# A change to a kernel

A Trainium2 kernel in raw Bass. Each change is traced through the code before it is run; then its result is given, and at the end why.

## The inputs

From the reference program:

~~~python
D_MODEL = 1024
BATCH = 1
SEQ = 1024
DEPTH = 1
DEC_BATCH = 8
DEC_SEQ = 1
PAST_LEN = 256
PAGE_SIZE = 128
SSM_INNER = 2 * D_MODEL
SSM_HEAD_DIM = 64
SSM_HEADS = SSM_INNER // SSM_HEAD_DIM
SSM_GROUPS = 4
SSM_STATE = 128
SSM_CONV = 4
SSM_CHUNK = 128
SSM_GN = SSM_GROUPS * SSM_STATE
SSM_CONV_DIM = SSM_INNER + 2 * SSM_GN
ATTN_HEAD_DIM = 64
ATTN_HEADS = D_MODEL // ATTN_HEAD_DIM
ATTN_KV_HEADS = 4
ATTN_WIDTH = ATTN_HEADS * ATTN_HEAD_DIM
IDX_HEADS = 4
IDX_DIM = 64
IDX_WEIGHT_SCALE = IDX_HEADS ** -0.5 * IDX_DIM ** -0.5
TOPK_MAX = 256
Q_BLOCK = 128
ROPE_THETA = 10000.0
FFN_HIDDEN = ((8 * D_MODEL + 3 * 256 - 1) // (3 * 256)) * 256
NORM_EPS = 1e-6
IN_SPLITS = (SSM_INNER, SSM_INNER, SSM_GN, SSM_GN, SSM_HEADS,
             ATTN_WIDTH, ATTN_KV_HEADS * ATTN_HEAD_DIM, ATTN_KV_HEADS * ATTN_HEAD_DIM,
             IDX_HEADS * IDX_DIM, IDX_DIM, IDX_HEADS, D_MODEL, D_MODEL)
IN_DIM = sum(IN_SPLITS)
kernel_name = 'ssd_dsa_gated_hybrid_step'
~~~

The reference program's inputs, by name, type and shape:

~~~text
x_prompt: float32 [1, 1024, 1024]
x_sample: float32 [8, 1, 1024]
cache_k: float32 [1, 20, 128, 4, 64]
cache_v: float32 [1, 20, 128, 4, 64]
cache_kidx: float32 [1, 20, 128, 64]
state_conv: float32 [1, 8, 3, 3072]
state_ssm: float32 [1, 8, 32, 64, 128]
page_table: int32 [8, 2]
c_prompt: float32 [1, 1024]
c_sample: float32 [8, 1024]
w_ada: float32 [1, 1024, 6144]
b_ada: float32 [1, 6144]
norm1_g: float32 [1, 1024]
w_in: float32 [1, 1024, 9060]
conv_w: float32 [1, 4, 3072]
conv_b: float32 [1, 3072]
dt_bias: float32 [1, 32]
a_log: float32 [1, 32]
d_skip: float32 [1, 32]
ssm_norm_g: float32 [1, 2048]
w_proj_ssm: float32 [1, 2048, 1024]
w_proj_attn: float32 [1, 1024, 1024]
w_out: float32 [1, 1024, 1024]
norm2_g: float32 [1, 1024]
w_ffn_in: float32 [1, 1024, 5632]
w_ffn_out: float32 [1, 2816, 1024]
final_g: float32 [1024]
~~~

## The kernel

This version passes the check below. Parts that the changes do not touch are left out, as marked.

~~~python
from contextlib import ExitStack
import concourse.bass as bass
from concourse import mybir
F32 = mybir.dt.float32
F32R = mybir.dt.float32r
I32 = mybir.dt.int32
BF16 = mybir.dt.bfloat16
ALU = mybir.AluOpType
ACT = mybir.ActivationFunctionType
AX = mybir.AxisListType
P = 128
D = 1024
SEQ, DEC = 1024, 8
NT = SEQ + DEC
TT = SEQ // P
KB = D // P
TC, CW = 3, NT // 3
EPS = 1e-6
INNER, HEADS, HD, GROUPS, NST, CONV = 2048, 32, 64, 4, 128, 4
GW = INNER // GROUPS
GH = HEADS // GROUPS
XBC = INNER + 2 * GROUPS * NST
AH, KVH = 16, 4
# ... lines 24 to 37 left out
SLAB = 2048
ADA_FIRST = 8
RING = 3
# ... lines 41 to 44 left out
def weight_slabs(A):
    slabs, span = [], {}
# ... lines 47 to 53 left out
        span[name][1] = len(slabs)
# ... lines 55 to 74 left out
def ring_landed(K, n):
    return K.landed[n % RING], 16 * sum(len(K.slabs[m]) for m in range(n % RING, n + 1, RING))
def ring_load(K, eng, stage, used):
    first, last = K.span[stage]
# ... lines 79 to 82 left out
def slab_of(K, n, k=KB):
    return K.ring[:, n % RING, :].rearrange("p (k n) -> p k n", k=k)
def first_norm(K, hT, source):
    nc, A, ps = K.nc, K.A, K.ps
    first, last = K.span["ada"]
    n_slabs = last - first
    SUMS, VECS, MODT, TURNS = 0, 2, 3, 4
    with ExitStack() as ctx:
        def sb(name, shape):
            return ctx.enter_context(nc.sbuf_tensor(name, shape, F32))
# ... lines 93 to 223 left out
        def _(pe):
            tr = nc.tensor.transpose
# ... lines 226 to 269 left out
def project(K, hT, T):
    nc, A, ps = K.nc, K.A, K.ps
    first, last = K.span["qkv"]
    n_slabs = last - first
    SMALL, QI, KK, V, Q0 = 0, 1, 2, 3, 4
    with ExitStack() as ctx:
        def sb(name, shape):
            return ctx.enter_context(nc.sbuf_tensor(name, shape, F32))
        stg = sb("stg", [P, 2, 9, 256])
        rot = sb("rot", [P, 2, 9, 256])
        tmp = sb("tmp", [P, 2, 256])
        gemm, out_of_ps = K.sem("qkv_in_psum"), K.sem("qkv_rows")
        t_a, t_b, rotated = K.sem("rope_cos_part"), K.sem("rope_sin_part"), K.sem("roped_tiles")
        dtT_ps, kept = K.sem("dtT_in_psum"), K.sem("sample_rows_kept")
# ... lines 284 to 288 left out
        def turns(s):
            r, lo, hi = rot[:, s % 2], slice(0, HD), slice(HD, P)
# ... lines 291 to 299 left out
            return [(lambda t, j=j: r[:, t, P * j:P * j + P], P,
                     [(full, T.qiT[:, j, :] if s == QI else T.qT[:, 2 * (s - Q0) + j, 0:SEQ])]) for j in range(2)]
        units = [(s, src, w, dst, h) for s in range(n_slabs) for src, w, dst in turns(s) for h in range(2)]
        units_before = [sum(1 for u in units if u[0] < s) for s in range(n_slabs + 1)]
        @block.sync
# ... lines 305 to 310 stand in the diff
            pool.wait_ge(rotated, roped_before[SMALL + 1])
# ... lines 312 to 324 left out
        def _(act):
            def rows(s):
                for t in range(9):
# ... lines 328 to 331 left out
                    dst = T.v[0:r, t, :] if s == V else stg[0:r, s % 2, t, 0:n]
# ... lines 333 to 428 left out
def select(K, hT, T):
    nc, A, ps = K.nc, K.A, K.ps
    first, last = K.span["gates"]
    with ExitStack() as ctx:
        def sb(name, shape):
            return ctx.enter_context(nc.sbuf_tensor(name, shape, F32))
# ... lines 435 to 445 left out
        gemm, sig_done, sig_out = K.sem("gate_sums"), K.sem("gate_sigmoids"), [K.store_sem(f"gate_out{i}") for i in range(2)]
# ... lines 447 to 625 left out
def attend(K, T):
    nc, A, ps = K.nc, K.A, K.ps
    with ExitStack() as ctx:
        def sb(name, shape):
            return ctx.enter_context(nc.sbuf_tensor(name, shape, F32))
# ... lines 631 to 643 left out
        bc_ps, y_scaled = K.sem("inv_spread_in_psum"), K.sem("y_scaled")
# ... lines 645 to 659 left out
        def _(pool):
            half = AH // 2
# ... lines 662 to 702 left out
        def _(pe):
            def qk_unit(n):
# ... lines 705 to 710 left out
                at, parts = chunks(i)
# ... lines 712 to 850 left out
def attend_samples(K, T):
    nc, A, ps = K.nc, K.A, K.ps
    KP = 2
    with ExitStack() as ctx:
        def sb(name, shape, dt=F32):
            return ctx.enter_context(nc.sbuf_tensor(name, shape, dt))
# ... lines 857 to 899 left out
        def _(pe):
            tr, mm = nc.tensor.transpose, nc.tensor.matmul
# ... lines 902 to 1043 left out
def steps(K, S):
    nc, A, ps = K.nc, K.A, K.ps
    NC = TT * HEADS
    W = NC + DEC
    with ExitStack() as ctx:
        def sb(name, shape):
            return ctx.enter_context(nc.sbuf_tensor(name, shape, F32))
        u, e, z, t, p = (sb("dt_" + n, [P, W]) for n in "uezts")
        a_row, a_col = sb("a_row", [P, HEADS]), sb("a_col", [HEADS, 1])
        head_x = sb("head_x", [HEADS, INNER])
        spread = sb("spread", [HEADS, 17])
        mod = sb("mod3", [P, 4 * D])
# ... lines 1056 to 1061 stand in the diff
        head_in, step = K.sem("head_in"), K.sem("dt_step")
        arg_ready, exp_done, a_done = K.sem("dt_arg"), K.sem("dt_exp"), K.sem("a_exp")
# ... lines 1064 to 1067 left out
        def _(sp):
# ... lines 1069 to 1071 left out
            for s in K.finished:
                sp.sem_clear(s)
# ... lines 1074 to 1079 left out
        def _(act):
            nc.scalar.activation(a_row[:], K.heads_row[:, 1, :], ACT.Exp).then_inc(a_done, 1)
# ... lines 1082 to 1087 stand in the diff
            for bank, dst in ((0, S.e_acs[:].rearrange("p c h -> p (c h)")), (1, S.d_end[:].rearrange("p c h -> p (c h)")),
                              (2, S.c_dec[:].rearrange("p c h -> p (c h)"))):
                nc.scalar.activation(dst, ps[:, bank, 0:NC], ACT.Exp).then_inc(decays, 1)
            for b in range(4):
                r, bank = P if b % 2 == 0 else DEC, 4 + 2 * (b % 2)
                act.wait_ge(gate_ps, b + 1)
# ... lines 1094 to 1103 stand in the diff
            pe.wait_ge(who_done, 4)
# ... lines 1105 to 1136 left out
        def _(dve):
            n = [0]
            v = nc.vector
            def link(ins):
# ... lines 1141 to 1146 stand in the diff
                v.tensor_tensor(who[:], who[:], K.ident[:, 32 * q:32 * q + 9], ALU.add).then_inc(who_done, 1)
            link(v.memset(u[:, NC:W], 0.0))
            link(v.tensor_tensor(u[:, 0:NC].rearrange("p (c h) -> p c h", h=HEADS), K.dt_raw[:],
                                 K.heads_row[:, 0, :].unsqueeze(1).to_broadcast([P, TT, HEADS]), ALU.add))
            link(v.tensor_scalar(u[0:HEADS, NC:W], K.dtT_raw[:], K.heads_col[:, 0:1], None, ALU.add))
# ... lines 1152 to 1164 left out
            dt3 = u[:, 0:NC].rearrange("p (c h) -> p c h", h=HEADS)
            link(v.tensor_copy(S.dt[:], dt3))
            link(v.tensor_scalar(a_row[:], a_row[:], -1.0, None, ALU.mult))
            v.tensor_tensor(S.dta[:], dt3, a_row[:].unsqueeze(1).to_broadcast([P, TT, HEADS]), ALU.mult).then_inc(dta_done, 1)
            link(v.tensor_scalar(a_col[:], a_col[:], -1.0, None, ALU.mult))
# ... lines 1170 to 1175 stand in the diff
            dve.wait_ge(modT_step, 1)
# ... lines 1177 to 1179 left out
            v.tensor_tensor(sc, sc, K.vecs[:, 128:136].unsqueeze(2).to_broadcast([P, KB, 9]), ALU.mult)
            dve.wait_ge(spread_ps, 1)
# ... lines 1182 to 1190 stand in the diff
    NPRE, NPOST = 4, 3
    with ExitStack() as ctx:
        def sb(name, shape):
            return ctx.enter_context(nc.sbuf_tensor(name, shape, F32))
        pre = sb("pre", [P, NPRE, PW])
        post = sb("post", [P, NPOST, SEQ])
# ... lines 1197 to 1216 stand in the diff
        post_done, tails = K.sem("post_done"), K.sem("tails_kept")
        post_out = [K.store_sem(f"post_stored{i}") for i in range(NPOST)]
        z_out = [K.store_sem(f"z_stored{i}") for i in range(2)]
        st_in, st_used = K.store_sem("conv_state_in"), K.sem("conv_state_turned")
        rows_ps, rows_done, rows_out = K.sem("tail_rows_in_psum"), K.sem("tail_rows_done"), K.store_sem("tail_rows_stored")
        cs_sum, cs_done = K.sem("sample_conv_sum"), K.sem("sample_conv_done")
        diag, bc_ps, bc_used = K.sem("bc_diag_done"), K.sem("bc_in_psum"), K.sem("bc_used")
        s_in, s_dec, s_new, s_out = K.store_sem("states_in"), K.sem("states_decayed"), K.sem("states_new"), K.store_sem("states_stored")
        sstep, ysq_done, yss_ps, yroot, yrooted = (K.sem(n) for n in (
            "sample_ssm_step", "ysq_done", "ysq_summed", "yroot_arg", "yroot_done"))
        old_out = K.store_sem("old_conv_rows_stored")
        block = ctx.enter_context(nc.Block())
        blocks = [("z", 0, j) for j in range(4)]
# ... lines 1230 to 1239 stand in the diff
        def states(g, q, name):
            heads = A[name][0, 4 * q:4 * q + 4, GH * g:GH * g + GH]
            return heads.rearrange("b h p n -> b (h p) n").rearrange("b (k q) n -> q b k n", q=P)
        @block.sync
        def _(sp):
            def load_slab(n):
                for place, src in K.slabs[n]:
                    sp.dma_start(place(K.ring[:, n % RING, :]), src).then_inc(K.landed[n % RING], 16)
# ... lines 1248 to 1252 left out
            def load_states(h):
                for b in range(4):
                    sp.dma_start(stt[:, b], states(h // 2, h % 2, "state_ssm")[:, b]).then_inc(s_in, 16)
# ... lines 1256 to 1263 left out
            def conv_rows(g):
                sp.wait_ge(rows_done, 2 * (g + 1))
                for f in range(FBS):
                    c = P * feature(g, f)
                    sp.dma_start(A["conv_prompt"][0, 0, :, c:c + P], tail_rows[0:3, f, :]).then_inc(rows_out, 16)
                    sp.dma_start(A["conv_sample"][0, :, 2, c:c + P], tail_rows[3:11, f, :]).then_inc(rows_out, 16)
# ... lines 1270 to 1272 left out
            for f in range(FBS):
# ... lines 1274 to 1277 left out
                if f == NPRE - 1:
                    sp.dma_start(A["conv_sample"][0, :, 0:2, :], A["state_conv"][0, :, 1:3, :]).then_inc(old_out, 16)
                    load_conv_rows(0)
# ... lines 1281 to 1290 stand in the diff
                    if u == raw_at[g] + 5:
                        exchange_states(2 * g)
                    if u == raw_at[g] + 10:
                        exchange_states(2 * g + 1)
            sp.wait_ge(s_out, 16 * 8 * GROUPS)
            sp.wait_ge(rows_out, 16 * 2 * FBS * GROUPS)
            sp.wait_ge(old_out, 16)
        @block.gpsimd
        def _(pool):
            v = nc.gpsimd
# ... lines 1301 to 1353 stand in the diff
                    pe.wait_ge(yroot, g)
# ... lines 1355 to 1361 stand in the diff
                pe.wait_ge(tails, FBS * (g + 1))
                for f in range(FBS):
                    t = tr(ps[0:11, 6 + f // 3, P * (f % 3):P * (f % 3) + P], tail[:, f, :], K.ident[:])
                t.then_inc(rows_ps, 1)
            def spread(g, q):
                h = 2 * g + q
                pe.wait_ge(diag, 2 * h + 2)
# ... lines 1369 to 1372 left out
                for k in range(2):
                    mm(ps[:, 6 + k, :], K.ones[:], bc_diag[:, k].rearrange("p b n -> p (b n)"),
                       start=True, stop=True).then_inc(bc_ps, 1)
            def sum_sample_squares(g):
                pe.wait_ge(ysq_done, g + 1)
                for j in range(4):
                    a = mm(ps[:, 5, 0:DEC], K.ones[:], ysq[:, j, :], start=(j == 0), stop=(j == 3))
                a.then_inc(yss_ps, 1)
# ... lines 1381 to 1387 stand in the diff
                    if u == raw_at[g]:
                        raw_rows(g)
                    for q in range(2):
                        if u == spread_at[g][q]:
# ... lines 1392 to 1395 left out
        def _(act):
# ... lines 1397 to 1402 left out
            def keep_z(u):
                i, c = u // TC, u % TC
                b = nth("z", i)
                act.wait_ge(gemm, u + 1)
# ... lines 1407 to 1411 left out
                a.activation(zb[:, b % 2, CW * c:CW * c + w], ps[:, u % 4, 0:w], ACT.Silu).then_inc(z_done, 1)
# ... lines 1413 to 1415 left out
            def keep_x(u):
                i, c = u // TC, u % TC
                q = FBS + nth("x", i)
                act.wait_ge(gemm, u + 1)
                if c == 0:
                    act.wait_ge(conv_done, q - NPRE + 1)
# ... lines 1422 to 1428 stand in the diff
                    silu(first_silu.index(u))
                for (g, f), end in last_unit.items():
                    if u == end + 3:
                        silu(FBS * g + f)
                for g in range(GROUPS):
                    if u == raw_at[g]:
                        act.wait_ge(rows_ps, g + 1)
                        if g:
                            act.wait_ge(rows_out, 16 * 2 * FBS * g)
                        for half in range(2):
                            a.copy(tail_rows[:, 3 * half:3 * half + 3, :].rearrange("p f c -> p (f c)"),
                                   ps[0:11, 6 + half, 0:3 * P]).then_inc(rows_done, 1)
                    if u == raw_at[g] + 1:
                        act.wait_ge(cs_sum, g + 1)
                        a.activation(cx[:], ct[:], ACT.Silu).then_inc(cs_done, 1)
# ... lines 1444 to 1451 left out
        def _(dve):
# ... lines 1453 to 1458 left out
            def convolve(g, f):
# ... lines 1460 to 1471 left out
                v.tensor_copy(tail[:, f, :], src[:, SEQ:PW]).then_inc(tails, 1)
# ... lines 1473 to 1481 left out
            def sample_conv(g):
# ... lines 1483 to 1486 left out
                dve.wait_ge(st_used, g + 1)
                dve.wait_ge(tails, FBS * (g + 1))
                if g:
                    dve.wait_ge(cs_done, g)
                def tap(i):
                    return wg[:, i, :].unsqueeze(2).to_broadcast([P, FBS, DEC])
                old = ps[:, 5, 0:24 * FBS].rearrange("p (f b j) -> p f b j", f=FBS, j=3)
                link(v.tensor_tensor(ct[:], tail[:, :, 3:11], tap(3), ALU.mult), sstep, nss)
                link(v.tensor_tensor(ct[:], ct[:], tap(4), ALU.add), sstep, nss)
                for i in range(3):
                    w8 = tmp[:, 0, 0, 0:FBS * DEC].rearrange("p (f b) -> p f b", f=FBS)
# ... lines 1498 to 1503 left out
            def sample_states(g, q):
                h = 2 * g + q
                hx = S.hx[:, 4 * g:4 * g + 4, :]
                if q == 0:
                    dve.wait_ge(cs_done, g + 1)
# ... lines 1509 to 1533 left out
            def sample_gate(g):
                hx = S.hx[:, 4 * g:4 * g + 4, :]
# ... lines 1536 to 1573 left out
def scan(K, S, W, hT):
    nc, A, ps = K.nc, K.A, K.ps
    N = TT * GROUPS
    NIN, NOUT = SEG_BUFS, 5
    CB_B, SEG, SUM, OFF_Y, Y_T, XT = 0, 1, 3, 4, 5, 7
    CB, BT, SQ = slice(0, P), slice(P, 2 * P), slice(2 * P, 4 * P)
    with ExitStack() as ctx:
        def sb(name, shape):
            return ctx.enter_context(nc.sbuf_tensor(name, shape, F32))
# ... lines 1583 to 1591 left out
        yT = sb("ssm_yT", [P, NOUT, 4, P])
        spreads, logs = sb("ssm_rms", [P, 2, 2 * P]), sb("ssm_log", [P, 2, 2 * P])
# ... lines 1594 to 1603 stand in the diff
        y_read, yd_ps, yo_ps, sp_ps = K.sem("y_read"), K.sem("ydiag_in_psum"), K.sem("yoff_in_psum"), K.sem("state_in_psum")
        yo_done, s_scaled, s_done = K.sem("yoff_done"), K.sem("state_decayed"), K.sem("state_done")
        y_ps, ygated, ysquared, yfolded, ysum_ps, ylog, yinv, ynormed, eps_set = (K.sem(n) for n in (
            "y_in_psum", "y_gated", "y_squared", "y_squares_folded", "y_squares_summed", "y_log", "y_inverse", "y_normed", "eps_set"))
        yT_out = [K.store_sem(f"ssm_yT_stored{i}") for i in range(NOUT)]
        fin_ps, fin_done, fin_out = K.sem("final_in_psum"), K.sem("final_done"), K.store_sem("final_stored")
# ... lines 1610 to 1612 left out
        def head_cols(vec, n):
            c, g = at(n)
# ... lines 1615 to 1620 stand in the diff
                c, g = at(n)
# ... lines 1622 to 1624 left out
            for n in range(N):
                c, g = at(n)
                cols = slice(P * c, P * c + P)
                if n >= NIN:
                    sp.wait_ge(xd_done, n - NIN + 1)
                    sp.wait_ge(sp_ps, n - NIN + 1)
                sp.dma_start(post[:, n % NIN], A["s_post"].rearrange("f p n -> p f n")[:, FBS * g:FBS * g + FBS, cols])\
                    .then_inc(post_in[n % NIN], 16)
                if n >= NIN:
                    sp.wait_ge(ygated, n - NIN + 1)
                sp.dma_start(z[:, n % NIN], A["s_z"].rearrange("f p n -> p f n")[:, 4 * g:4 * g + 4, cols])\
                    .then_inc(z_in[n % NIN], 16)
# ... lines 1637 to 1655 left out
        def _(pool):
            v = nc.gpsimd
            def decay_state(n):
# ... lines 1659 to 1662 left out
                v.tensor_tensor(sh, sh, head_cols(S.c_dec, n), ALU.mult).then_inc(s_scaled, 1)
            def weigh(n):
# ... lines 1665 to 1667 left out
                v.tensor_tensor(by_head(xw[:, n % 2]), by_head(xdt[:, n % 2]), head_cols(S.d_end, n), ALU.mult).then_inc(xw_done, 1)
# ... lines 1669 to 1672 left out
            def load_sums(n):
# ... lines 1674 to 1680 stand in the diff
                load_sums(n)
# ... lines 1682 to 1692 left out
        def _(pe):
            tr, mm = nc.tensor.transpose, nc.tensor.matmul
            def front(n):
                c, g = at(n)
                x = post[:, n % NIN]
                pe.wait_ge(post_in[n % NIN], 16 * (n // NIN + 1))
# ... lines 1699 to 1707 left out
                tr(ps[:, CB_B, BT], x[:, 4], K.ident[:])
                mm(ps[:, CB_B, CB], x[:, 4], x[:, 5], start=True, stop=True).then_inc(cb_ps, 1)
                pe.wait_ge(seg_in[n % NIN], 16 * (n // NIN + 1))
                if n:
                    pe.wait_ge(m_done, n)
# ... lines 1713 to 1719 stand in the diff
            def carried(n):
# ... lines 1721 to 1724 left out
                mm(ps[:, OFF_Y, :], post[:, n % NIN, 5], state[:, g], start=True, stop=True).then_inc(yo_ps, 1)
# ... lines 1726 to 1782 left out
        def _(act):
# ... lines 1784 to 1807 left out
            def skip(n):
                g = at(n)[1]
                act.wait_ge(post_in[n % NIN], 16 * (n // NIN + 1))
                if n >= 2:
                    act.wait_ge(y_read, n - 1)
# ... lines 1813 to 1818 stand in the diff
            keep_b(0)
# ... lines 1820 to 1831 left out
            for g in range(GROUPS):
                act.wait_ge(fin_ps, g + 1)
                a.copy(fin[:, g].rearrange("p k n -> p (k n)"), ps[:, OFF_Y, :]).then_inc(fin_done, 1)
        @block.vector
        def _(dve):
# ... lines 1837 to 1860 left out
            def mask(n):
# ... lines 1862 to 1865 left out
                v.tensor_tensor(m[:, n % 2], ps[:, SEG:SEG + 2, :].rearrange("p a (h l) -> p (a h) l", l=P),
                                cb_b[:, n % 2, CB].unsqueeze(1).to_broadcast([P, GH, P]), ALU.mult).then_inc(m_done, 1)
# ... lines 1868 to 1872 left out
            def advance(n):
                c, g = at(n)
                dve.wait_ge(sp_ps, n + 1)
                if c:
                    dve.wait_ge(s_scaled, n - GROUPS + 1)
# ... lines 1878 to 1883 stand in the diff
                if 1 <= n <= N:
# ... lines 1885 to 1895 left out
def second_slabs(A):
    slabs, span = [], {}
# ... lines 1898 to 1902 left out
        span[name][1] = len(slabs)
# ... lines 1904 to 1917 left out
class SplitRing:
    def __init__(self, K, kept):
        self.nc = K.nc
        self.slabs, self.span = second_slabs(K.A)
        self.raw = K.ring
        self.landed = [kept("raw_slab_landed0"), kept("raw_slab_landed1")]
        self.hi_done, self.split = kept("w_hi_done"), kept("w_split")
    def make_room(self, ctx):
        self.hi = ctx.enter_context(self.nc.sbuf_tensor("w_hi", [P, 2, SLAB], F32R))
        self.lo = ctx.enter_context(self.nc.sbuf_tensor("w_lo", [P, 2, SLAB], F32R))
    def load(self, eng, n):
# ... lines 1929 to 1932 left out
        nk, parts = self.slabs[n]
        for at, src in parts:
            dst = self.raw[:, n % 2, :].rearrange("p (k n) -> p k n", n=256 if nk == KB else 512)
            w = src.shape[2]
            eng.dma_start(dst[:, 0:nk, at:at + w], src).then_inc(self.landed[n % 2], 16)
    def load_stage(self, eng, stage):
        first, last = self.span[stage]
        for n in range(first + 3, last + 3):
            self.load(eng, n)
    def split_slab(self, pool, n, used=None):
# ... lines 1943 to 1948 left out
        raw, hi, lo = (a[:, n % 2, 0:w] for a in (self.raw, self.hi, self.lo))
# ... lines 1950 to 1952 left out
    def split_stage(self, pool, stage, used):
        first, last = self.span[stage]
# ... lines 1955 to 1959 left out
def product(nc, out, terms):
    for i, (ah, al, bh, bl) in enumerate(terms):
        nc.tensor.matmul(out, ah, bl, start=(i == 0), stop=False)
        nc.tensor.matmul(out, ah, bh, start=False, stop=False)
        mm = nc.tensor.matmul(out, al, bh, start=False, stop=(i == len(terms) - 1))
    return mm
def merge(K, W, merged, h_hi, h_lo):
    nc, A, ps = K.nc, K.A, K.ps
    first = W.span["merge"][0]
    PU = KB * TC
    NU = 3 * PU
    with ExitStack() as ctx:
        def sb(name, shape, dt=F32):
            return ctx.enter_context(nc.sbuf_tensor(name, shape, dt))
        raw, part = sb("m_raw", [P, 2, KB, CW]), sb("m_part", [P, 2, CW])
# ... lines 1975 to 1979 left out
        hi, lo = chunk_slots(h_hi, hi4), chunk_slots(h_lo, lo4)
        raw_in, sig_in = [K.sem(f"m_raw_in{i}") for i in range(2)], [K.sem(f"m_sig_in{i}") for i in range(2)]
        hi_done, split = K.sem("m_hi_done"), K.sem("m_split")
        gemm, freed, done = K.sem("m_sums"), K.sem("m_bank_free"), K.sem("merge_added")
# ... lines 1984 to 1986 left out
        def parts(q):
# ... lines 1988 to 2041 left out
        def _(pe):
            for u in range(NU):
# ... lines 2044 to 2051 left out
                wh, wl = W.pair(n)
# ... lines 2053 to 2090 left out
def project_out_and_norm(K, W, merged, x, hi, lo, source):
    nc, A, ps = K.nc, K.A, K.ps
    first = W.span["out"][0]
    shift, scale = K.modT[:, 2, :, :], K.modT[:, 3, :, :]
    LAST = 3 * 9
    with ExitStack() as ctx:
        def sb(name, shape, dt=F32):
            return ctx.enter_context(nc.sbuf_tensor(name, shape, dt))
# ... lines 2099 to 2104 left out
        x_in, gate_in, gemm = K.sem("o_x_in"), K.sem("o_gate_in"), K.sem("o_sums")
# ... lines 2106 to 2153 left out
        def _(pe):
# ... lines 2155 to 2171 left out
            for s in range(4):
                wh, wl = W.pair(first + s)
# ... lines 2174 to 2245 left out
def ffn(K, W, x, h_hi, h_lo):
    nc, A, ps = K.nc, K.A, K.ps
    first = W.span["ffn"][0]
    parts = ffn_parts()
    with ExitStack() as ctx:
        def sb(name, shape, dt=F32):
            return ctx.enter_context(nc.sbuf_tensor(name, shape, dt))
# ... lines 2253 to 2266 left out
        def _(sp):
# ... lines 2268 to 2272 left out
            for t in range(9):
                sp.wait_ge(done, t + 1)
                dst = A["y_prompt"][0, P * t:P * t + P, :] if t < TT else A["y_sample"][:, 0, :]
# ... lines 2276 to 2285 left out
        def _(pe):
            n, i, d = first, 0, 0
            for f0, nf in parts:
                for f in range(nf):
                    pe.wait_ge(W.split, n + 1)
                    wh, wl = W.pair(n)
# ... lines 2292 to 2302 left out
                for h in range(2):
                    pe.wait_ge(W.split, n + 1)
                    wh, wl = W.pair(n)
# ... lines 2306 to 2374 left out
def program(nc, A):
    K = Chip()
    K.nc, K.A = nc, A
    K.slabs, K.span = weight_slabs(A)
# ... lines 2379 to 2387 left out
    with ExitStack() as ctx:
        def sb(name, shape, into=None):
            return (into or ctx).enter_context(nc.sbuf_tensor(name, shape, F32))
        K.lent = []
        kept = lambda name: ctx.enter_context(nc.semaphore(name))
        def lend(name):
            K.lent.append(nc.alloc_semaphore(name=name))
            return K.lent[-1]
        def release(sems):
            for s in reversed(sems):
                nc.release_semaphore(s)
        K.sem = lend
# ... lines 2400 to 2405 left out
        K.store_sem = stores.__getitem__
        K.ps = ctx.enter_context(nc.psum_tensor("ps", [P, 8, 512], F32))
        K.landed = [kept(f"slab_landed{i}") for i in range(RING)]
        K.ident_in, K.const_in = kept("ident_in"), kept("const_in")
        K.ident = sb("ident", [P, P])
        K.vecs = sb("vecs", [P, 152])
        K.modT = sb("modT", [P, 4, KB, 9])
        K.cT = sb("cT", [P, KB, 32])
        K.ysT = sb("ysT", [P, INNER // P, DEC])
        K.ring = sb("ring", [P, RING, SLAB])
        mid = ctx.enter_context(ExitStack())
# ... lines 2417 to 2422 stand in the diff
        with ExitStack() as first:
            K.le, K.gt, K.ones, K.diag_off = (sb(n, [P, P], first) for n in ("le", "gt", "ones", "diag_off"))
            K.heads_row, K.heads_col = sb("heads_row", [P, 3, HEADS], first), sb("heads_col", [HEADS, 3], first)
# ... lines 2426 to 2431 stand in the diff
                T.wi = sb("wi", [P, TT + 1, IH], att)
# ... lines 2433 to 2435 left out
                with ExitStack() as keys:
                    T.kT = sb("kT", [P, KVH, SEQ], keys)
                    T.bias = keys.enter_context(nc.sbuf_tensor("sel_bias", [P, BIAS_AT[TT]], BF16))
                    with ExitStack() as index:
                        T.kiT, T.qiT = sb("kiT", [P, SEQ], index), sb("qiT", [P, 2, SEQ], index)
# ... lines 2441 to 2446 stand in the diff
            K.finished, K.lent = K.lent, []
            with ExitStack() as rec:
# ... lines 2449 to 2472 stand in the diff
        "c_prompt", "c_sample", "w_ada", "b_ada", "norm1_g", "w_in", "conv_w", "conv_b", "dt_bias", "a_log",
        "d_skip", "ssm_norm_g", "w_proj_ssm", "w_proj_attn", "w_out", "norm2_g", "w_ffn_in", "w_ffn_out", "final_g"]
_OUTS = [("y_prompt", (1, SEQ, D)), ("y_sample", (DEC, 1, D)),
         ("k_prompt", (1, 1, SEQ, KVH, HD)), ("v_prompt", (1, 1, SEQ, KVH, HD)), ("kidx_prompt", (1, 1, SEQ, HD)),
         ("conv_prompt", (1, 1, CONV - 1, XBC)), ("ssm_prompt", (1, 1, HEADS, HD, NST)),
         ("k_sample", (1, DEC, 1, KVH, HD)), ("v_sample", (1, DEC, 1, KVH, HD)), ("kidx_sample", (1, DEC, 1, HD)),
         ("conv_sample", (1, DEC, CONV - 1, XBC)), ("ssm_sample", (1, DEC, HEADS, HD, NST))]
def shape_constants():
# ... lines 2481 to 2483 left out
    half = HD // 2
# ... lines 2485 to 2518 left out
~~~

## The check

Each version is built for the chip and then run in the instruction-level simulator with its race detector on. The run must end, and the outputs must be finite and agree with the reference within bounds. A version can fail by a data race, a semaphore race, a deadlock, NaN or inf, wrong values, a read of memory that it has not written, or a refusal by the build. The simulator fills memory that was never written with NaN and refuses most reads of bytes that still belong to an earlier tile.

## Change 1, to the kernel above

~~~diff
--- before.py
+++ after.py
@@ -305,6 +305,8 @@
         def _(sp):
             for dst, name in ((K.cos, "k_cos"), (K.sin, "k_sin")):
                 sp.dma_start(dst[:], A[name]).then_inc(K.const_in, 16)
+            for s in K.finished:
+                sp.sem_clear(s)
             ring_load(K, sp, "qkv", lambda i: (gemm, 9 * i + 9) if i else (dtT_ps, 1))
         @block.gpsimd
         def _(pool):
@@ -1056,6 +1058,7 @@
         who = sb("mod_who", [P, 9])
         mod_bias = sb("mod_bias", [9, 4 * D])
         gate_sb = sb("gate_sb", [P, 4, D])
+        h_rounded = K.sem("h_rounded")
         mod_done, who_done = K.sem("mod_done"), K.sem("mod_who_done")
         mod_in, modT_ps, modT_step = K.sem("mod3_in"), K.sem("modT3_in_psum"), K.sem("modT3_step")
         gate_ps, gate_done, gate_out = K.sem("gate_in_psum"), K.sem("gate_done"), K.sem("gate_stored")
@@ -1082,6 +1085,9 @@
             nc.scalar.activation(a_col[:], K.heads_col[:, 1:2], ACT.Exp).then_inc(a_done, 1)
             act.wait_ge(arg_ready, 1)
             nc.scalar.activation(e[:], e[:], ACT.Exp).then_inc(exp_done, 1)
+            for c in range(TC):
+                cols = slice(CW * c, CW * c + CW)
+                nc.scalar.copy(S.h_hi[:, :, cols], K.hT[:, :, cols]).then_inc(h_rounded, 1)
             act.wait_ge(sdec_arg, 1)
             nc.scalar.activation(spread[:, 0:DEC], spread[:, 0:DEC], ACT.Exp).then_inc(sdec, 1)
             act.wait_ge(sums, 1)
@@ -1094,10 +1100,12 @@
                 nc.scalar.copy(gate_sb[0:r, b, :], ps[0:r, bank:bank + 2, :].rearrange("p a n -> p (a n)")).then_inc(gate_done, 1)
         @block.gpsimd
         def _(pool):
+            split_stream_slab(K, S, pool, 0)
             pool.wait_ge(mod_in, 32)
             for c0, n in ((D, 2 * D), (0, D), (3 * D, D)):
                 cols = slice(c0, c0 + n)
                 nc.gpsimd.tensor_tensor(mod[0:9, cols], mod[0:9, cols], mod_bias[:, cols], ALU.add).then_inc(mod_done, 1)
+            split_stream_slab(K, S, pool, 1)
         @block.tensor
         def _(pe):
             pe.wait_ge(mod_done, 1)
@@ -1141,6 +1149,7 @@
                 n[0] += 1
                 ins.then_inc(step, 1)
                 dve.wait_ge(step, n[0])
+            v.scalar_tensor_tensor(S.which[:], K.ident[:, 0:GH], -1.0, K.ident[:, GH:2 * GH], ALU.mult, ALU.subtract)
             v.tensor_copy(who[:], K.ident[:, 0:9]).then_inc(who_done, 1)
             for q in range(1, 4):
                 dve.wait_ge(who_done, q)
@@ -1170,6 +1179,10 @@
             link(v.tensor_copy(spread[:, DEC:2 * DEC], u[0:HEADS, NC:W]))
             link(v.tensor_copy(spread[:, 16:17], K.heads_col[:, 2:3]))
             v.tensor_scalar(spread[:, 0:DEC], u[0:HEADS, NC:W], a_col[:], None, ALU.mult).then_inc(sdec_arg, 1)
+            for c in range(TC):
+                cols = slice(CW * c, CW * c + CW)
+                dve.wait_ge(h_rounded, c + 1)
+                v.tensor_tensor(S.h_lo[:, :, cols], K.hT[:, :, cols], S.h_hi[:, :, cols].bitcast(F32), ALU.subtract)
             dve.wait_ge(decays, 3)
             dve.wait_ge(modT_ps, 1)
             v.tensor_copy(K.modT[:, 2:4].rearrange("p a k s -> p (a k s)"), ps[:, 3, 272:416]).then_inc(modT_step, 1)
@@ -1182,9 +1195,16 @@
             link(v.tensor_copy(S.hx[:].rearrange("p b s -> p (b s)"), ps[:, 3, 0:17 * 16]))
 FBS = 6
 SEG_BUFS = 4
+def split_stream_slab(K, S, pool, j):
+    n = K.span["g0"][0] + j
+    pool.wait_ge(*ring_landed(K, n))
+    raw, hi, lo = K.ring[:, n % RING, :], S.w_hi[:, j % 2, :], S.w_lo[:, j % 2, :]
+    K.nc.gpsimd.tensor_copy(hi, raw).then_inc(K.sw_rounded, 1)
+    pool.wait_ge(K.sw_rounded, j + 1)
+    K.nc.gpsimd.tensor_tensor(lo, raw, hi.bitcast(F32), ALU.subtract).then_inc(K.sw_split, 1)
 def feature(g, f):
     return 4 * g + f if f < 4 else (16 + g if f == 4 else 20 + g)
-def stream(K, hT, S):
+def stream(K, S):
     nc, A, ps = K.nc, K.A, K.ps
     first = K.span["g0"][0]
     PW = CONV - 1 + NT
@@ -1197,20 +1217,20 @@
         zb = sb("z_block", [P, 2, SEQ])
         zs = sb("zs", [P, 4 * GROUPS, DEC])
         tail = sb("tail", [P, FBS, 11])
-        tail_rows = sb("tail_rows", [11, FBS, P])
-        st_rows = sb("st_rows", [DEC * 3, FBS, P])
+        small_rows = sb("small_rows", [32 + DEC * 3, FBS, P])
+        tail_rows, st_rows = small_rows[0:11], small_rows[32:32 + DEC * 3]
         wg = sb("wg", [P, 5, FBS])
         cx, ct = sb("cx", [P, FBS, DEC]), sb("ct", [P, FBS, DEC])
         xdt_s = sb("xdt_s", [P, 4, DEC])
-        bc_diag = sb("bc_diag", [P, 2, 4, P])
         stt = sb("stt", [P, 4, 4, NST])
-        tmp = sb("stmp", [P, 2, 4, NST])
         ysum = sb("ysum", [P, 4, DEC])
         ysq, yrs = sb("ysq", [P, 4, DEC]), sb("yrs", [P, DEC])
-        acs = ctx.enter_context(nc.sbuf_tensor("acs_rows", [HEADS, 2, SEQ], F32R))
-        which = sb("which_head", [2 * GH, GH])
+        with ExitStack() as early:
+            acs = early.enter_context(nc.sbuf_tensor("acs_rows", [HEADS, 2, SEQ], F32R))
+        bc_diag = sb("bc_diag", [P, 2, 4, P])
+        tmp = sb("stmp", [P, 2, 4, NST])
         acs_ps, acs_done, acs_out = K.sem("acs_in_psum"), K.sem("acs_split"), K.store_sem("acs_stored")
-        ones_set, which_set, heads_set, segw_in = K.sem("seg_ones_set"), K.sem("which_set"), K.sem("seg_heads_set"), K.store_sem("segw_in")
+        ones_set, segw_in = K.sem("seg_ones_set"), K.store_sem("segw_in")
         pre_in = [K.sem(f"pre_in{i}") for i in range(NPRE)]
         gemm, pre_done, z_done = K.sem("block_sums"), K.sem("pre_done"), K.sem("z_done")
         conv_zeroed, conv_step, conv_done = K.sem("conv_zeroed"), K.sem("conv_step"), K.sem("conv_done")
@@ -1230,10 +1250,12 @@
         for g in range(1, GROUPS):
             blocks += [("x", g, f) for f in range(FBS)] + [("z", g, j) for j in range(4)]
         NU = TC * len(blocks)
+        NSLAB = len(blocks) // 2
+        h_hi, h_lo = S.h_hi, S.h_lo
         z_end = [12 + 30 * g for g in range(GROUPS)]
         raw_at = [11 if g == 0 else z_end[g] - 10 for g in range(GROUPS)]
         spread_at = [[raw_at[g] + 3, raw_at[g] + 7] for g in range(GROUPS)]
-        sum_at = [raw_at[g] + 12 for g in range(GROUPS)]
+        sum_at = [raw_at[g] + 13 for g in range(GROUPS)]
         last_unit = {(b[1], b[2]): TC * i + TC - 1 for i, b in enumerate(blocks) if b[0] == "x"}
         def nth(kind, i):
             return sum(1 for b in blocks[:i] if b[0] == kind)
@@ -1281,10 +1303,12 @@
                     load_states(0)
             for s in K.finished:
                 sp.sem_clear(s)
-            for u in range(NU + 4):
-                if u < NU and u % (2 * TC) == 2 * TC - 1 and first + u // (2 * TC) + RING < len(K.slabs):
-                    sp.wait_ge(gemm, u + 1)
-                    load_slab(first + u // (2 * TC) + RING)
+            for u in range(NU + 6):
+                if u % (2 * TC) == 0:
+                    for j in ([0, 1] if u == 0 else [u // (2 * TC) + 1]):
+                        if j + RING < NSLAB:
+                            sp.wait_ge(K.sw_split, j + 1)
+                            load_slab(first + j + RING)
                 for g in range(GROUPS):
                     if u == raw_at[g] + 1:
                         conv_rows(g)
@@ -1301,53 +1325,54 @@
             v.memset(pre[:, :, 0:CONV - 1], 0.0).then_inc(conv_zeroed, 1)
             v.tensor_copy(S.segw[:].rearrange("r g c s -> r (g c) s"),
                           K.ones[:].unsqueeze(1).to_broadcast([P, GROUPS * TT, P])).then_inc(ones_set, 1)
-            v.tensor_scalar(S.segm[:].rearrange("r i (h l) -> r (i h) l", l=P),
-                            K.ones[:].unsqueeze(1).to_broadcast([P, SEG_BUFS * GH, P]), 0.0, None, ALU.mult).then_inc(ones_set, 1)
-            v.tensor_tensor(which[:], K.ident[0:2 * GH, 0:GH], K.ident[0:2 * GH, GH:2 * GH], ALU.add).then_inc(which_set, 1)
-            pool.wait_ge(which_set, 1)
-            pool.wait_ge(ones_set, 2)
-            for i in range(SEG_BUFS):
-                v.tensor_scalar(S.segm[0:2 * GH, i].rearrange("r (h l) -> r h l", l=P),
-                                which[:].unsqueeze(2).to_broadcast([2 * GH, GH, P]), -1.0, None, ALU.mult).then_inc(heads_set, 1)
             pool.wait_ge(acs_done, 2)
             pool.dma_start(A["s_acs"].rearrange("t h n -> h t n"), acs[:]).then_inc(acs_out, 16)
             pool.wait_ge(acs_out, 16)
+            pool.wait_ge(ones_set, 1)
             for t in range(2):
                 pool.dma_start(S.segw[GH * t:GH * t + GH].rearrange("h g c s -> h g (c s)"),
                                A["s_acs"][t].rearrange("(g h) n -> h g n", h=GH)).then_inc(segw_in, 16)
+            def spread_bc(h):
+                g, q = h // 2, h % 2
+                pool.wait_ge(cs_done, g + 1)
+                if h:
+                    pool.wait_ge(bc_ps, 2 * h)
+                for k in range(2):
+                    v.tensor_tensor(bc_diag[:, k], K.ident[:].unsqueeze(1).to_broadcast([P, 4, P]),
+                                    cx[:, 4 + k, 4 * q:4 * q + 4].unsqueeze(2).to_broadcast([P, 4, P]), ALU.mult)\
+                        .then_inc(diag, 1)
+            def decay_states(h):
+                g, q = h // 2, h % 2
+                pool.wait_ge(s_in, 16 * 4 * (h + 1))
+                for b in range(4):
+                    d = v.tensor_tensor(stt[:, b], stt[:, b],
+                                        S.hx[:, 4 * g:4 * g + 4, 4 * q + b].unsqueeze(2).to_broadcast([P, 4, NST]),
+                                        ALU.mult)
+                d.then_inc(s_dec, 1)
+            for j in range(NSLAB):
+                if 2 <= j + 1 < NSLAB:
+                    if j:
+                        pool.wait_ge(gemm, 2 * TC * j)
+                    split_stream_slab(K, S, pool, j + 1)
+                for h in range(2 * GROUPS):
+                    if spread_at[h // 2][h % 2] // (2 * TC) == j:
+                        spread_bc(h)
+                        decay_states(h)
             pool.wait_ge(segw_in, 32)
-            for g in range(GROUPS):
-                for q in range(2):
-                    h = 2 * g + q
-                    pool.wait_ge(cs_done, g + 1)
-                    if h:
-                        pool.wait_ge(bc_ps, 2 * h)
-                    for k in range(2):
-                        v.tensor_tensor(bc_diag[:, k], K.ident[:].unsqueeze(1).to_broadcast([P, 4, P]),
-                                        cx[:, 4 + k, 4 * q:4 * q + 4].unsqueeze(2).to_broadcast([P, 4, P]), ALU.mult)\
-                            .then_inc(diag, 1)
-                    pool.wait_ge(s_in, 16 * 4 * (h + 1))
-                    for b in range(4):
-                        d = v.tensor_tensor(stt[:, b], stt[:, b],
-                                            S.hx[:, 4 * g:4 * g + 4, 4 * q + b].unsqueeze(2).to_broadcast([P, 4, NST]),
-                                            ALU.mult)
-                    d.then_inc(s_dec, 1)
         @block.tensor
         def _(pe):
             tr, mm = nc.tensor.transpose, nc.tensor.matmul
             def unit(u):
                 i, c = u // TC, u % TC
-                n = first + i // 2
                 if u % (2 * TC) == 0:
-                    pe.wait_ge(*ring_landed(K, n))
+                    pe.wait_ge(K.sw_split, i // 2 + 1)
                 if u >= 4:
                     kind, before = blocks[(u - 4) // TC][0], (u - 4) // TC
                     pe.wait_ge(*((z_done if kind == "z" else pre_done), TC * nth(kind, before) + (u - 4) % TC + 1))
-                w = slab_of(K, n)
-                for k in range(KB):
-                    a = mm(ps[:, u % 4, 0:CW], w[:, k, P * (i % 2):P * (i % 2) + P], hT[:, k, CW * c:CW * c + CW],
-                           start=(k == 0), stop=(k == KB - 1))
-                a.then_inc(gemm, 1)
+                wh, wl = (w[:, i // 2 % 2, :].rearrange("p (k n) -> p k n", k=KB) for w in (S.w_hi, S.w_lo))
+                w, cols = slice(P * (i % 2), P * (i % 2) + P), slice(CW * c, CW * c + CW)
+                product(nc, ps[:, u % 4, 0:CW], [
+                    (wh[:, k, w], wl[:, k, w], h_hi[:, k, cols], h_lo[:, k, cols]) for k in range(KB)]).then_inc(gemm, 1)
             def raw_rows(g):
                 pe.wait_ge(st_in, 16 * FBS * (g + 1))
                 if g:
@@ -1355,7 +1380,7 @@
                 else:
                     pe.wait_ge(acs_done, 2)
                 for f in range(FBS):
-                    t = tr(ps[:, 5, 24 * f:24 * f + 24], st_rows[:, f, :], K.ident[0:24, 0:24])
+                    t = tr(ps[:, 5, 24 * f:24 * f + 24], st_rows[:, f, :], K.ident[32:56, 32:56])
                 t.then_inc(st_used, 1)
                 if g:
                     pe.wait_ge(bc_used, 2 * g)
@@ -1381,7 +1406,7 @@
             for c in range(TT):
                 a = mm(ps[0:HEADS, 4 + c // 4, P * (c % 4):P * (c % 4) + P], S.dta[:, c, :], K.le[:], start=True, stop=True)
             a.then_inc(acs_ps, 1)
-            for u in range(NU + 4):
+            for u in range(NU + 6):
                 if u < NU:
                     unit(u)
                 for g in range(GROUPS):
@@ -1422,7 +1447,7 @@
                     act.wait_ge(tails, q - NPRE + 1)
                 a.copy(pre[:, q % NPRE, CONV - 1 + CW * c:CONV - 1 + CW * c + CW], ps[:, u % 4, 0:CW]).then_inc(pre_done, 1)
             first_silu = [3, 4, 6, 8, 9, 11]
-            for u in range(NU + 6):
+            for u in range(NU + 7):
                 if u < NU:
                     (keep_z if blocks[u // TC][0] == "z" else keep_x)(u)
                 if u in first_silu:
@@ -1594,10 +1619,11 @@
         eps = sb("ssm_eps", [P, 1])
         later = ctx.enter_context(nc.sbuf_tensor("seg_later", [P, P], F32R))
         ident4 = ctx.enter_context(nc.sbuf_tensor("seg_ident4", [P, 4, P], F32R))
+        segm = ctx.enter_context(nc.sbuf_tensor("segm", [P, SEG_BUFS, GH * P], F32R))
         fin = K.ring[:, 2, :].rearrange("p (g k n) -> p g k n", g=GROUPS, k=4)
         post_in, z_in = ([K.sem(f"{n}_chunk_in{i}") for i in range(NIN)] for n in ("post", "z"))
         seg_in = [K.store_sem(f"acs_chunk_in{i}") for i in range(NIN)]
-        mask_set = K.sem("seg_mask_set")
+        mask_set, heads_set = K.sem("seg_mask_set"), [K.sem(f"seg_heads_set{i}") for i in range(2)]
         xd_done, seg_ps, m_exp, m_done = (K.sem(n) for n in ("xd_done", "seg_in_psum", "m_exp", "m_done"))
         cb_ps, cb_done, xt_ps = K.sem("cb_b_in_psum"), K.sem("cb_b_done"), K.sem("xt_in_psum")
         xdt_done, xw_done = K.sem("xdt_done"), K.sem("xw_done")
@@ -1615,6 +1641,8 @@
             return vec[:, c, GH * g:GH * g + GH].unsqueeze(2).to_broadcast([P, GH, HD])
         def by_head(ap):
             return ap.rearrange("p (h d) -> p h d", d=HD)
+        def seg_heads(i):
+            return segm[:, i].rearrange("r (h l) -> r h l", l=P), S.which[:].unsqueeze(2).to_broadcast([P, GH, P])
         @block.sync
         def _(sp):
             def store(n):
@@ -1674,7 +1702,9 @@
                 c, g = at(n)
                 if n >= NIN:
                     pool.wait_ge(seg_ps, n - NIN + 1)
-                pool.dma_start(S.segm[2 * GH:2 * GH + 2, n % NIN].rearrange("t (h l) -> t h l", l=P),
+                else:
+                    pool.wait_ge(heads_set[n % 2], n // 2 + 1)
+                pool.dma_start(segm[2 * GH:2 * GH + 2, n % NIN].rearrange("t (h l) -> t h l", l=P),
                                A["s_acs"][:, GH * g:GH * g + GH, P * c:P * c + P]).then_inc(seg_in[n % NIN], 16)
             v.memset(eps[:], EPS).then_inc(eps_set, 1)
             for n in range(NIN):
@@ -1713,7 +1743,7 @@
                 else:
                     pe.wait_ge(mask_set, 2)
                 for half in range(2):
-                    mm(ps[:, SEG + half, :], S.segw[:, g, c, :], S.segm[:, n % NIN, 4 * P * half:4 * P * half + 4 * P],
+                    mm(ps[:, SEG + half, :], S.segw[:, g, c, :], segm[:, n % NIN, 4 * P * half:4 * P * half + 4 * P],
                        start=True, stop=False)
                     t = mm(ps[:, SEG + half, :], later[:], ident4[:].rearrange("p h l -> p (h l)"), start=False, stop=True)
                 t.then_inc(seg_ps, 1)
@@ -1813,6 +1843,9 @@
                 for j in range(4):
                     d = a.activation(xd[:, n % 2, j], post[:, n % NIN, j], ACT.Copy, scale=S.hx[:, 4 * g + j, 16:17])
                 d.then_inc(xd_done, 1)
+            for i in range(1, SEG_BUFS, 2):
+                dst, heads = seg_heads(i)
+                a.copy(dst, heads).then_inc(heads_set[1], 1)
             a.copy(later[:], K.diag_off[:]).then_inc(mask_set, 1)
             a.copy(ident4[:], K.ident[:].unsqueeze(1).to_broadcast([P, 4, P])).then_inc(mask_set, 1)
             act.wait_ge(eps_set, 1)
@@ -1878,6 +1911,9 @@
                     v.tensor_tensor(state[:, g], state[:, g], ps[:, SUM, :], ALU.add).then_inc(s_done, 1)
                 else:
                     v.tensor_copy(state[:, g], ps[:, SUM, :]).then_inc(s_done, 1)
+            for i in range(0, SEG_BUFS, 2):
+                dst, heads = seg_heads(i)
+                v.tensor_copy(dst, heads).then_inc(heads_set[0], 1)
             prepare(0)
             mask(0)
             for n in range(N + 3):
@@ -2417,6 +2453,7 @@
         K.hT = hT = mid.enter_context(nc.sbuf_tensor("hT", [P, KB, NT], F32, side="right"))
         W = SplitRing(K, kept)
         K.att_in = kept("att_landed")
+        K.sw_rounded, K.sw_split = kept("stream_w_rounded"), kept("stream_w_split")
         xp, xs = A["x_prompt"][0], A["x_sample"][:, 0]
         def x_tile(t):
             return xp[P * t:P * t + P, :] if t < TT else xs
@@ -2426,6 +2463,7 @@
             K.dt_raw, K.dtT_raw = sb("dt_raw", [P, TT, HEADS], first), sb("dtT_raw", [HEADS, DEC], first)
             first_norm(K, hT, x_tile)
             with ExitStack() as att:
+                K.finished, K.lent = K.lent, []
                 T = Chip()
                 T.qT = sb("qT", [P, KB, NT], att)
                 T.v = sb("v", [P, TT + 1, KVH * HD], att)
@@ -2441,6 +2479,7 @@
                         with ExitStack() as rope:
                             K.cos, K.sin = (sb(n, [P, TT + 1, HD], rope) for n in ("cos", "sin"))
                             project(K, hT, T)
+                            release(K.finished)
                         select(K, hT, T)
                     attend(K, T)
                 attend_samples(K, T)
@@ -2449,24 +2488,29 @@
                 S = Chip()
                 S.dt, S.dta, S.d_end, S.e_acs, S.c_dec = (sb("s_" + n, [P, TT, HEADS], rec) for n in ("dt", "dta", "end", "e", "c"))
                 S.hx = sb("s_hx", [P, INNER // P, 17], rec)
-                S.segw = rec.enter_context(nc.sbuf_tensor("segw", [P, GROUPS, TT, P], F32R))
-                S.segm = rec.enter_context(nc.sbuf_tensor("segm", [P, SEG_BUFS, GH * P], F32R))
+                S.which = sb("which_head", [P, GH], rec)
                 S.ysT = K.ysT
-                steps(K, S)
+                mid.close()
+                with ExitStack() as parts:
+                    S.h_lo, S.h_hi = (parts.enter_context(nc.sbuf_tensor(n, [P, KB, NT], F32R, side="right")) for n in ("s_h_lo", "s_h_hi"))
+                    S.w_hi, S.w_lo = (parts.enter_context(nc.sbuf_tensor(n, [P, 2, SLAB], F32R, side="right")) for n in ("s_w_hi", "s_w_lo"))
+                    steps(K, S)
+                    release(K.finished)
+                    S.segw = rec.enter_context(nc.sbuf_tensor("segw", [P, GROUPS, TT, P], F32R))
+                    K.finished, K.lent = K.lent, []
+                    stream(K, S)
                 release(K.finished)
                 K.finished, K.lent = K.lent, []
-                stream(K, hT, S)
-                release(K.finished)
-                K.finished, K.lent = K.lent, []
-                scan(K, S, W, K.hT)
+                merged = mid.enter_context(nc.sbuf_tensor("merged", [P, KB, NT], F32, side="right"))
+                scan(K, S, W, merged)
                 release(K.finished)
         with ExitStack() as second:
             W.make_room(second)
             with ExitStack() as mlp:
                 h_hi, h_lo = (mlp.enter_context(nc.sbuf_tensor(n, [P, KB, NT], F32R)) for n in ("h_hi", "h_lo"))
-                merge(K, W, hT, h_hi, h_lo)
+                merge(K, W, merged, h_hi, h_lo)
                 x1 = sb("x1", [P, 9, D], mlp)
-                project_out_and_norm(K, W, hT, x1, h_hi, h_lo, x_tile)
+                project_out_and_norm(K, W, merged, x1, h_hi, h_lo, x_tile)
                 mid.close()
                 ffn(K, W, x1, h_hi, h_lo)
 _INS = ["x_prompt", "x_sample", "cache_k", "cache_v", "cache_kidx", "state_conv", "state_ssm", "page_table",
~~~

### Trace

1. The hunks, in order.
- project: sync clears `K.finished`, now first_norm's semaphores.
- steps: new `h_rounded`. ACT writes `S.h_hi`, DVE writes `S.h_lo` and `S.which`, Pool splits slabs 0 and 1 into `S.w_hi`/`S.w_lo`.
- `split_stream_slab` is new; it uses `K.sw_rounded` and `K.sw_split`.
- stream buffers: `small_rows` holds both row sets, and `acs` lives in a stack `early` closed before `bc_diag` and `tmp` are made.
- stream loops: sync refills on `sw_split`, Pool interleaves splits with spreads and decays, PE uses `product`, PE transposes from partition 32, `sum_at` moves by one, and loops lengthen.
- scan: `segm` becomes local, filled by DVE (0, 2) and ACT (1, 3) under `heads_set`.
- program: `mid` closes early, `merged` is new, and semaphore release changes.

2. Semaphore recycling. After first_norm, `K.finished` holds its semaphores; project clears them on sync while lending others, and `release(K.finished)` follows project's block. Attention's are moved at `rec`, cleared in steps and released after it. Those of steps are cleared in stream. `sw_rounded` and `sw_split` are kept, so no clear touches them. Each set is cleared once, in a later block than its use.

3. Is `K.hT` destroyed before steps reads it? `mid.close()` frees the right side, and `s_h_lo`, allocated first with the same shape and 4-byte elements, takes hT's bytes. ACT rounds chunk c from hT into `h_hi`, then `dve.wait_ge(h_rounded, c + 1)` precedes `h_lo = hT - h_hi` on the same columns. That is an in-place subtract, element on element; later chunks use other columns (0:344, 344:688, 688:1032). ACT has finished reading a chunk before DVE overwrites it.

4. Slab splits and ring. Blocks number 4 + 30 = 34, so NU = 102 and NSLAB = 17. Slabs 0 and 1 are split in steps (`sw_split` = 2). In stream, Pool j=1 waits `gemm` 6 and writes slab 2 to half 0, which slab 0 used in units 0 to 5. PE unit 12 waits `sw_split` 3. Middle: j=8 waits gemm 48, splits slab 9 into half 1 after slab 7's units 42 to 47. Last: j=15 waits 90 and splits slab 16. Sync at u=6 waits `sw_split` 3 before refilling the slot of slab 2; at u=78 it waits 15 and loads slab 17 only if below NSLAB, so it does not. The counts agree.

5. Does Pool's interleaving deadlock? `spread_at[0]` = [14, 18], so h=0 falls at j=2 and h=1 at j=3. At j=3 Pool first waits gemm 18, then splits slab 4, then waits `bc_ps` 2 and `s_in` 128. PE issues unit 18 before `spread(0, 1)`, and of the splits unit 18 needs only `sw_split` 4, given at j=2. Sync issues `exchange_states(0)` at u=16, having needed `sw_split` 4 at u=12. The last pair, 95 and 99, falls at j=15 and 16. `sum_at[3]` = 92 + 13 = 105, below NU + 6 = 108. No cycle shows in these lines.

6. Operands. `st_rows` is `small_rows[32:56]` and the identity is `K.ident[32:56, 32:56]`: both start at partition 32, which the Trainium skill's TensorE page allows as a row tile. `which` gives -1 at rows h and h+8, zero elsewhere, as `ident[:, 0:8]` times -1 minus `ident[:, 8:16]`. It is written across 128 partitions in steps and read in scan.

7. `segm`. For n = 0..3 Pool waits `heads_set[n % 2]` at n//2 + 1: 1, 1, 2, 2. DVE fills 0 then 2, ACT 1 then 3. Rows 16 and 17 are then overwritten by the DMA, and PE waits `seg_in`. Who overwrites those rows is settled by these waits.

8. `acs` reuse. `acs` is [32, 2, 1024] of 4 bytes: 8192 bytes per partition. After `early` closes, `bc_diag` (2·4·128·4 = 4096) and `tmp` (4096) occupy exactly those bytes. So `tmp[:, 0, 0, 0:48]` shares bytes with `acs[:, 1, 0:48]` on partitions 0 to 31. Pool's DMA `A["s_acs"]... , acs[:]` reads acs and completes on `acs_out`.

9. What orders reuse after that DMA? For `bc_diag`, Pool itself waits `acs_out` 16 before `spread_bc`, so that half closes. For `tmp`, the writer is DVE: `sample_conv(0)` sets `w8 = tmp[:, 0, 0, 0:FBS * DEC]` after `st_used` 1 and `tails` 6. `st_used` comes from PE `raw_rows(0)` at u=11, which waits `acs_done` 2: the production of acs, not the end of its DMA.

10. Can another path carry `acs_out` to DVE? Only Pool waits it in the printed code. Pool's signals after that are `segw_in`, `sw_rounded` and `sw_split` 3 onward, `diag` and `s_dec`. PE first needs `sw_split` 3 at unit 12, after `raw_rows(0)` at u=11. Sync needs it at u=6, but the transposed rows were loaded before (`load_conv_rows(0)` is in the loop ahead of that), and the printed u loop has no post stores. Might DVE convolve group 1 first, and so inherit `sw_split` 3? Block ("x", 1, 0) ends at unit 14, while ACT waits `cs_sum` 1 at u=12 before `keep_x(13)`; that order would hang the passing kernel. So `sample_conv(0)` comes before it.

11. Hidden DVE lines (1453 to 1458, 1483 to 1486) could name `acs_out`, but they are unchanged, and with a separate acs buffer the old code needed no such wait. The Trainium skill's DMA page says only the full completion increment shows that a DMA is done; issue early in time is no order.

12. Weighing. Ring, splits, recycling and in-place rounding close. The open item is DVE's first write of `tmp` in `sample_conv(0)` against the DMA's read of `acs`, with no printed chain from `acs_out`. Values would likely be right, since the DMA is issued long before, so the forecast is a reported data race. The remaining doubt is a wait in the unprinted DVE lines.

Verdict before the run: it fails with a data race (chance of passing: 37 in 100).

### Result

The version failed with a data race.

~~~text
RaceCondition: Single-core race (core 0)
WRITE(stmp) without proper synchronization with prior op READ(acs_rows) that updates acs_stored to 16, but this WRITE only waited on acs_stored >= 0. The prior op is SDMA packets on SWDGE queue 0 (qPoolDynamic) engines 0,1,2,3,4,5,6,7,8,9,10,11,12,13,14,15 (#15 on engine 0).
Prior Instruction I-10103 :  PL DMACopy wait:S[acs_split]>=2 out=[dt.float32r@s_acs_set:[[1024, 32], [32768, 2], [1, 1024]]] in=[dt.float32r@acs_rows_set:[[2048, 32], [1024, 2], [1, 1024]]] queue=qPoolDynamic mode=Copy oob_is_err=True cce_op=AluOpType.bypass single_packet=False ant_dge_precooked=False  update:S[acs_stored]+=16
Current Instruction I-13453 : DVE TensorTensor wait:S[sample_ssm_step]>=3 out=[dt.float32@stmp_set:[[1024, 128], [1, 48]]] in=[dt.float32@ps_set+2560:[[4096, 128], [3, 48]], dt.float32@wg_set:[[30, 128], [1, 6], [0, 8]]] op=AluOpType.mult  update:S[sample_ssm_step]++1
~~~

## Trying a fix

Steps 8 to 10 found it: DVE's `w8` write to `stmp` (I-13453) has no wait on `acs_stored`, while I-10103 still reads `acs_rows`. The repair makes DVE wait for 16 before its first `tmp` write; `bc_diag`, Pool's half, already follows that wait.

~~~diff
--- before.py
+++ after.py
@@ -1514,4 +1514,6 @@
                 if g:
                     dve.wait_ge(cs_done, g)
+                else:
+                    dve.wait_ge(acs_out, 16)
                 def tap(i):
                     return wg[:, i, :].unsqueeze(2).to_broadcast([P, FBS, DEC])
~~~

`acs_out` reaches 16 only when the whole DMA is complete, and DVE program order carries that to every later `tmp` write. The DMA needs `acs_done` 2, which `st_used` 1 already implies, so no new cycle arises. No space or count changes. The remaining risk is a second fault, later in `stream` or in `scan`, where `segm` and `merged` are new and many lines are left out. Chance of passing: 75 in 100.

The patched version passed the check.

The run confirms that the DVE wait removes the reported race and that no other fault showed; the patched version was not run on a chip. The patch cures the fault. DVE's work from that point in `sample_conv(0)` on is now held until the DMA is complete, including the two `ct` operations, which do not touch `tmp`. Keeping `acs` allocated until `tmp` has bytes of its own would also remove the conflict, but would give up the byte sharing; that was not run, and whether it fits in memory is not shown.

## Why change 1 failed

The rule that decides the case is in the Trainium skill's DMA page: only the full completion increment shows that a DMA is done, so a write over its source must be ordered after that increment, unless the order of the same DMA queue and engines already covers the read. In the passing kernel `acs` stayed allocated through `stream`, with bytes apart from `tmp`, so no such order was needed. A chip has the same hazard: a late DMA would store overwritten values in `s_acs`. Whether timing would ever expose it is not run.

The trace in hindsight. The trace's forecast was right, and by the real cause. Steps 8 to 10 decided it and hold: shared bytes, a DVE writer, and `st_used` resting on `acs_done`.

Step 4 is false in "at u=78 it waits 15". There j = 14 and 14 + 3 = 17 is not below 17, so the guard skips the wait and the load together; the last refill is at u=72, waiting for 14 and loading slab 16.

The `u` loop that step 10 reads is printed, but the body of `exchange_states`, which it calls, is not, and step 11 left DVE's hidden lines open. The message settles both, since nothing carried `acs_stored` to DVE. The trace named no second fault, and the patched version passed with none.

To carry over. When a buffer's scope is closed early so that later tensors reuse its bytes, list every engine or DMA that writes those tensors, and for each such write find an order, direct or through other engines, that descends from the completion of every earlier access to the old bytes that it overwrites. For a DMA that reads the old buffer this means its full completion increment, not merely the production of the data that it reads, unless the order of the same DMA queue and engines already covers the read.
